# A change to a kernel

A Trainium2 kernel in raw Bass. Each change is traced through the code before it is run; then its result is given, and at the end why.

## The inputs

From the reference program:

~~~python
D_MODEL = 2048
BATCH = 1
SEQ = 256
DEPTH = 1
MOBA_HEADS = 8
MOBA_HEAD_DIM = 128
MOBA_WIDTH = MOBA_HEADS * MOBA_HEAD_DIM
MOBA_BLOCK = 256
MOBA_TOPK = 3
MOBA_Q_CHUNK = 64
PARTIAL_ROPE_DIM = MOBA_HEAD_DIM // 4
MLA_HEADS = 8
MLA_NOPE_DIM = 128
MLA_ROPE_DIM = 64
MLA_V_DIM = 128
MLA_Q_RANK = 512
MLA_KV_RANK = 256
MLA_WIDTH = MLA_HEADS * MLA_V_DIM
MLA_Q_BLOCK = 128
ROPE_THETA = 500000.0
D_FF = -(-8 * D_MODEL // (3 * 256)) * 256
EPS = 1e-6
N_BRANCHES = 2
IN_SIZES = (MOBA_WIDTH, MOBA_WIDTH, MOBA_WIDTH, MLA_Q_RANK, MLA_KV_RANK, MLA_ROPE_DIM, N_BRANCHES * D_MODEL)
IN_COLS = sum(IN_SIZES)
N_MIXERS = 4
HEAD_DIM = 64
N_HEADS = D_MODEL // HEAD_DIM
N_KV_HEADS = N_HEADS // 4
GQA_GROUP = N_HEADS // N_KV_HEADS
WINDOW = 128
Q_BLOCK = 128
DIFF_HEADS = D_MODEL // (2 * HEAD_DIM)
DIFF_V_DIM = 2 * HEAD_DIM
HGRN_HEAD_DIM = 128
HGRN_HEADS = D_MODEL // HGRN_HEAD_DIM
HGRN_CHUNK = 64
IDX_HEADS = 16
IDX_DIM = 64
TOPK_MAX = 256
D_FF_2 = 5632
CONV_WIDTH = 3
def setup_inputs(seed=0):
    out = dict(first_inputs(seed))
    for name, value in second_inputs(seed + 1).items():
        if name != "x":
            out[name + "_2"] = value
    return out
def setup_inputs(seed=0):
    import zlib
    import numpy as np
    out = dict(_drawn_inputs(seed))
    spreads = {}
    factors = {'attn_norm': 4.994, 'q_norm': 8.0, 'kv_norm': 7.242, 'swa_sinks_2': 3.174, 'ffn_norm': 8.0}
    for name, (base, spread) in spreads.items():
        noise = np.random.default_rng([zlib.crc32(name.encode()), seed]).standard_normal(out[name].shape)
        drawn = base * np.exp(spread * noise) if base else spread * noise
        out[name] = __import__('jax').numpy.asarray(drawn.astype(out[name].dtype))
    for name, factor in factors.items():
        out[name] = (out[name] * factor).astype(out[name].dtype)
    return out
~~~

## The kernel

This version passes the check below. Parts that the changes do not touch are left out, as marked.

~~~python
import math
from contextlib import ExitStack
import numpy as np
import concourse.bass as bass
from concourse import mybir
F32 = mybir.dt.float32
F32R = mybir.dt.float32r
BF16 = mybir.dt.bfloat16
I32 = mybir.dt.int32
ALU = mybir.AluOpType
ACT = mybir.ActivationFunctionType
AX = mybir.AxisListType.X
P = 128
D = 2048
S = 256
KT = D // P
FF = 5632
NF = FF // 512
FT = FF // P
# ... lines 20 to 25 left out
SUMS = (0, 1, 2)
PLAIN = (3, 4, 5, 6, 7)
NS = len(SUMS)
DU = ((4, 8, 12), (4, 8, 12, 16, 5, 9))
NU = len(DU[0]) + len(DU[1])
EXP = (4, 8, 12, 16, 5, 9)
VU = ((0, 1, 2, 3, 4, 5), (1, 2, 3, 4, 5, 6, 7))
VW = ((3, 3, 3, 3, 3, 3), (3, 3, 3, 3, 3, 4, 3))
VFIRST = (10, 3)
VCLOSE = ((20, 20), (21, 18))
VROWS = (0, 1, 2, 3, 4, 5, 6, 7)
VROW = (0, 1, 2, 3, 4, 5, 1, 2, 3, 4, 5, 6, 7)
VTILES = 5
# ... lines 39 to 45 stand in the diff
    def product(stage, weight, cols, kt, k_from=0, groups=None):
        for g in groups or range(len(cols)):
            c, n = cols[g]
            for k in range(k_from, kt, 2):
                rows.append((stage, g, k, min(2, kt - k), n, weight, c))
    n4 = [(512 * i, 512) for i in range(4)]
    gates = [(3904 + D * ab + 512 * n, 512) for n in range(4) for ab in range(2)]
    product("c", "w_in", [(3072, 512), (3584, 320)], KT)
    product("qkv", "w_in", [(512 * i, 512) for i in range(6)], KT)
    product("g", "w_in", gates, KT, 0, range(4))
    product("uq", "w_uq", [(384 * i, 384) for i in range(4)], 4)
# ... lines 57 to 77 left out
    for k0, k1 in ((0, 8), (8, 12), (12, 14), (14, 16)):
        product("post", "swa_w_out_2", n4, k1, k0, [0, 1])
# ... lines 80 to 84 left out
    for kind, i, p in last_steps():
        for j in ((i,) if kind == "w" else (i, i + 1) if kind == "c" else ()):
            rows.append(("dn2", j, 2 * p, 2, 512, "ffn_w_down_2", 512 * j))
# ... lines 88 to 130 left out
def down_chunks(chunks, stage="dn"):
# ... lines 132 to 187 left out
    slot, before, used = [], [], {}
# ... lines 189 to 195 left out
    slot, before, load, used, loads = [0] * END, [None] * END, [0] * END, {}, {}
# ... lines 197 to 201 left out
        elif t in units:
# ... lines 203 to 206 left out
        before[t] = used[z][1] if z in used else None
# ... lines 208 to 214 left out
def groups_of(chunks):
    first, last, order = {}, {}, []
# ... lines 217 to 221 left out
        last[g] = t
    banks, before, rank, users = {}, {}, {}, {}
# ... lines 224 to 230 left out
        banks[g] = (2 * g[1], 2 * g[1] + 1) if g[0] == "dn2" else ((0, 1) if n % 2 == 0 else (2, 3))
        before[g] = users.get(banks[g])
        users[banks[g]] = g
    for g in sorted(before, key=lambda z: last[z]):
        for half in (1, 0) if g[0] == "up" else (0, 1):
# ... lines 236 to 290 left out
    for v, ends in enumerate(([OUT + 8 * (i + 1) for i in range(4)], (down[37], down[41], down[75], IN2))):
# ... lines 292 to 404 left out
def side_banks(steps, down):
    bank, before, last, n, free2 = {}, {}, {}, 0, []
# ... lines 407 to 437 left out
        self.eng, self.seen = eng, {}
    def wait_ge(self, sem, value):
        assert value > 0
        if value > self.seen.get(sem.name, 0):
            self.seen[sem.name] = value
            self.eng.wait_ge(sem, value)
def build(nc, A):
    ctx = ExitStack()
    with ctx:
# ... lines 447 to 453 left out
        def sems(names):
            return [ctx.enter_context(nc.semaphore("s_" + n)) for n in names.split()]
# ... lines 456 to 461 left out
        X = sb("X", [P, 2, D])
# ... lines 463 to 477 left out
        QT = at("QT", rH, 15360, [8, S])
        KTt = at("KTt", rH, 17408, [8, S])
        V = at("V", rH, 19456, [2, 1024])
        QR = at("QR", rH, 21504, [4, S])
        KR = at("KR", rW, 2304, [2, S])
# ... lines 483 to 507 left out
        C = at("C", rW, 2056, [3, S])
        KH = at("KH", rH, 0, [8, S], F32R)
        KL = at("KL", rH, 2048, [8, S], F32R)
        MG = at("MG", rH, 0, [2, D])
# ... lines 512 to 522 left out
        MG2 = at("MG2", rT, 0, [2, D])
# ... lines 524 to 527 left out
        LG = at("LG", rT, 4096, [2, 512])
        DG = at("DG", rC, 0, [2, P])
        NAT = at("NAT", rN, 0, [2, 1024])
        GB = at("GB", rN, 0, [D])
# ... lines 532 to 540 left out
        SS = sb("SS", [P, 9, 8])
        MEAN = sb("MEAN", [P, 9, 2])
# ... lines 543 to 555 left out
        RI = RP[:, :, :].rearrange("p t s -> p (t s)")
        R = RI.rearrange("p (s t) -> p t s", t=2)
        rs_x, rs_q, rs_kv, rs_2, rs_3, rs_4, rs_5, rs_6, rs_7, rs_34 = (RS[:, i, :] for i in range(10))
        bank = [ctx.enter_context(nc.psum_tensor(f"bank{i}", [P, 512], F32)) for i in range(8)]
        lines = nc.dram_tensor("bias_lines", [32, 384], F32)
        scales = nc.dram_tensor("scale_line", [P, 2], F32)
        l_raw = sems("raw0 raw1 raw2 raw3")
        s_cast, s_lo, s_mm, s_half, s_emptyA, s_emptyV = sems("cast lo mm half emptyA emptyV")
        s_cast0, s_lo0 = sems("cast0 lo0")
        l_xt = sems("fill0 fill1 fill2 fill3 fill4 fill5 fill6 fill7")
        l_raw += l_xt[:2 * NS]
        l_x = sems("x0 x1 x2 x3")
        l_ident, l_mask, l_freq, l_pos, l_gains, l_tb, l_oh, l_ng, l_sk = sems(
            "ident mask freq pos gains tb oh ng sk")
        l_cw, l_lines, l_gf, l_g1, l_g3, l_bt0, l_bt1, l_out = sems("cw lines gf g1 g3 bt0 bt1 out")
        s_sq, s_red, s_mean, s_rs, s_rs34, s_mhalf = sems("sq red mean rs rs34 mhalf")
        s_pf, s_ang, s_nn, s_sin, s_trig, s_gfn, s_biasmm, s_biasln = sems(
            "pf ang nn sin trig gfn biasmm biasln")
        s_ropep, s_rope, s_krdup = sems("ropep rope krdup")
        s_thi, s_T, s_Ttr = sems("thi T Ttr")
        s_ctr, s_chi, s_C, s_kz, s_krtr, s_kr = sems("ctr chi C kz krtr kr")
        s_qktr, s_qk, s_uqtr, s_uq, s_mktr, s_mk = sems("qktr qk uqtr uq mktr mk")
        s_yhi, s_Y, s_mtr, s_mhi, s_M, s_htr, s_H = sems("yhi Y mtr mhi M htr H")
        s_xs, s_xsum, s_exhi, s_ex, s_snap, s_sum, s_silu, s_hd, s_fhi, s_F = sems(
            "xs xsum exhi ex snap sum silu hd fhi F")
        s_wsum, s_fold = sems("wsum fold")
        s_ta, s_tb, s_tc = sems("sumA sumB sumC")
        s_score, s_msk, s_max, s_neg, s_exp, s_rcp, s_prob, s_ptr, s_pt, s_pv, s_y = sems(
            "score msk max neg exp rcp prob ptr pt pv y")
        s_sig, s_mix, s_xb = sems("sig mix xb")
        s_dupA, s_ktr, s_khi, s_k, s_qtr, s_qhi, s_q = sems("dupA ktr khi k qtr qhi q")
        s_psc, s_pbias, s_pmax, s_psink, s_pneg, s_pexp, s_psum, s_prcp, s_ppv = sems(
# ... lines 588 to 594 stand in the diff
        work = weight_steps(chunks)
        slot, slot_before = ring_slots(work)
        rslot, raw_before, raw_load = raw_slots(chunks)
        step_of = {(kind, t): u for u, (kind, t) in enumerate(work)}
        upto = [0] + [step_of["w", t] + 1 if ("w", t) in step_of else None for t in range(END)]
        stands = {u: t for u, (kind, t) in enumerate(work) if kind in "wCc"}
        loads = weight_loads(chunks)
        forms = form_order(chunks)
        table = unit_table()
        down_at = {st: down_chunks(chunks, st) for st in ("dn", "dn2")}
        form_rank = {p: r for r, (p, _) in enumerate(forms)}
# ... lines 606 to 621 left out
        def two(z):
            return z.rearrange("p (b n) -> p b n", b=2)
# ... lines 624 to 634 left out
        def rows_free(r):
            return s_mm, unit_steps(NU + max(m for m, x in enumerate(VROW) if x == r))["h"] + 1
# ... lines 637 to 640 left out
        XS0, XSUM0, EX0, SNAP0, FOLD0, MG0 = 2 * NS + 2, 4 * NS + 24, NS + 6, 2 * NF + 2, 16, 4
        def merged(t, i):
            return MG2[:, t, 512 * i:512 * (i + 1)]
        def hi_at(u):
            return whi[:, slot[u], :] if slot[u] < RING else WX[:, 0, :]
        def lo_at(u):
            return wlo[:, slot[u], :] if slot[u] < RING else WX[:, 1, :]
        def whole(u):
            kind, t = work[u]
# ... lines 650 to 657 left out
        def parted(z, src):
            return two(z) if len(src.shape) == 3 else z[:, 0:src.shape[-1]]
        def ahead(u, c):
            return c < len(work) and c <= u + RING and (slot_before[c] is None or slot_before[c] < u)
        first, last, order, banks, bank_before, emptied = groups_of(chunks)
# ... lines 663 to 669 left out
        for i in range(2, 6):
            side_bank["qtr", i, 0] = banks["in2", i // 2 + 2][i % 2]
            side_before["qtr", i, 0] = None
        for i in range(4):
            side_bank["ppv", i, 0] = banks["in2", 2][i % 2]
# ... lines 675 to 692 left out
        def emptied_at(g, half):
            by, value = emptied[g + (half,)]
            return (s_emptyA if by == "A" else s_emptyV), value
# ... lines 696 to 751 left out
        def sync_program(eng):
            sp = Seat(eng)
            def fetch(t):
                _, _, k0, a, n, name, c = chunks[t]
                if t in units and raw_before[t] < DN:
                    sp.wait_ge(s_mm, upto[DN])
                elif t in units and t >= DN2 and raw_before[t] < DN2:
                    sp.wait_ge(s_mm, upto[DN2])
# ... lines 760 to 787 left out
            for t in range(2):
                for c in range(4):
# ... lines 790 to 795 left out
                    xs = slice(512 * c, 512 * (c + 1))
                    eng.dma_start(out_v[:, t, xs], X[:, t, xs]).then_inc(l_out, 16)
            sp.wait_ge(l_out, 128)
        def gpsimd_program(eng):
# ... lines 800 to 837 left out
            po.wait_ge(s_mm, unit_steps(6)["h"] + 1)
            for z in range(2):
                po.wait_ge(*emptied_at(("up", NF - 1), z))
            eng.dma_start(GB[:, :], bass.AP(A["final_norm"].tensor, 0, [[0, P], [1, D]])).then_inc(l_gf, 16)
            row_rstd(4)
            po.wait_ge(s_mm, upto[IN2])
# ... lines 844 to 855 left out
            eng.dma_start(GB[:, :], bass.AP(A["norm_g_2"].tensor, D, [[0, P], [1, D]])).then_inc(l_g1, 16)
            heads_low(range(8, 16))
            row_rstd(6)
            po.wait_ge(s_mg, 4)
            sem, value = emptied_at(("post", 1), 1)
            po.wait_ge(sem, value)
            row_rstd(7)
            po.wait_ge(l_R, 16)
            eng.dma_start(GB[:, :], bass.AP(A["norm_g_2"].tensor, 3 * D, [[0, P], [1, D]])).then_inc(l_g3, 16)
            for t in range(2):
                po.wait_ge(s_mean, 9 + t)
                eng.tensor_tensor(RS[:, 8, t:t + 1], MEAN[:, 8, t:t + 1], MHALF[:, 0:1], ALU.pow).then_inc(s_rs, 1)
        def scalar_program(eng):
# ... lines 869 to 872 left out
            def square(src, r, col):
                if squares[0]:
                    ac.wait_ge(s_sq, squares[0])
                squares[0] += 1
                eng.activation(JK[:, 0:src.shape[-1]], src, ACT.Square,
                               accum_out=SS[:, r, col:col + 1]).then_inc(s_sq, 1)
            def cast(u):
# ... lines 880 to 891 left out
                if slot_before[u] is not None:
                    ac.wait_ge(s_mm, slot_before[u] + 1)
                src = whole(u)
                if u == 0:
                    n = chunks[0][4]
                    eng.copy(hi_at(0)[:, 0:n], src[:, 0:n]).then_inc(s_cast0, 1)
                    eng.copy(hi_at(0)[:, n:2 * n], src[:, n:2 * n]).then_inc(s_cast, 1)
                    return
                eng.copy(parted(hi_at(u), src), src).then_inc(s_cast, 1)
# ... lines 901 to 905 left out
            def empty(g):
                st, i = g
                b = [bank[z] for z in banks[g]]
                if st not in ("post", "rest", "dn2"):
                    ac.wait_ge(s_mm, upto[last[g] + 1])
                if st == "c":
# ... lines 912 to 916 left out
                    for t in range(2):
                        ac.wait_ge(*emptied_at(g, t))
                        square(nv[:, t, 0:(512, 256)[i]], 1 + i, t)
# ... lines 920 to 954 left out
                elif st in ("a", "b"):
                    gg = G[:, i, 0 if st == "a" else 1, :, :]
                    for t in range(2):
                        ac.wait_ge(*emptied_at(("g", 2 * i + (st == "b")), t))
# ... lines 959 to 974 left out
                        copy(nv[:, t, :], b[t][:, :], rs_34[:, t:t + 1]).then_inc(s_emptyA, 1)
                elif st == "part":
                    ac.wait_ge(s_mm, upto[PART])
                    for t in range(2):
                        copy(PR[:, i - 2, t, :], b[t][:, :]).then_inc(s_emptyA, 1)
                elif st == "post":
                    for t in range(2):
                        if t == 0:
                            ac.wait_ge(s_half, main_no[g] + 1)
                        else:
                            ac.wait_ge(s_mm, upto[last[g] + 1])
# ... lines 986 to 991 stand in the diff
                    for t in range(2):
                        ac.wait_ge(*emptied_at(g, t))
                        square(PR[:, i - 2, t, :], 6, 4 * t + i)
            def side(name, i, t):
                if name == "trig":
                    if i == 4:
                        ac.wait_ge(s_ang, 11)
                        eng.activation(sn, ang, ACT.Sin, bias=0.0, scale=1.0).then_inc(s_sin, 1)
                        ac.wait_ge(s_nn, 7)
                        eng.activation(cs, nn, ACT.Sin, bias=0.0, scale=1.0).then_inc(s_sin, 1)
                elif name == "sqx":
                    ac.wait_ge(l_x[i], 16)
                    for z in range(2):
                        square(X[:, z, 512 * i:512 * i + 512], 0, 4 * z + i)
# ... lines 1006 to 1023 left out
                elif name == "exp":
                    ac.wait_ge(s_neg, i + 1)
                    s, a = S1[:, i % 4, :], AS[:, i % 6, :]
                    for z, (lo, hi) in enumerate(((0, P), (P, 384))):
                        eng.activation(s[:, lo:hi], s[:, lo:hi], ACT.Exp, bias=a[:, 2 + z:3 + z], scale=1.0,
# ... lines 1029 to 1049 left out
                elif name == "ysplit":
                    ac.wait_ge(s_y, 2 * i + 2)
                    ac.wait_ge(s_mm, upto[G2 if i < 3 else BR])
# ... lines 1053 to 1059 left out
                elif name == "sqr":
                    for z in range(2):
                        ac.wait_ge(*emptied_at(("out" if i < 4 else "dn", i % 4), z))
                        square(X[:, z, 512 * (i % 4):512 * (i % 4 + 1)], 3 + i // 4, 4 * z + i % 4)
                elif name == "Tsp":
                    ac.wait_ge(s_Ttr, i + 1)
                    ac.wait_ge(s_mm, upto[(OUT, DN, PART)[i // 8]])
                    if 12 <= i < 16:
                        ac.wait_ge(s_mm, unit_steps(NU - 1)["h"] + 1)
                    if i >= 22:
                        ac.wait_ge(s_mg, 4)
# ... lines 1071 to 1089 left out
                elif name == "snap":
                    f, j = divmod(i, 2)
                    ends = ("C", num["gate", f, SUMS[-1]]), ("B", num["gate", f, SUMS[2]])
                    ac.wait_ge(s_mm, step_of[ends[j]] + 1)
                    if f:
                        ac.wait_ge(*emptied_at(("gate", f - 1) if j == 0 else ("up", f - 1), 0))
                    copy(ST[:, j, :], bank[6][:, :]).then_inc(s_snap, 1)
                elif name == "silu":
                    ac.wait_ge(s_rs, 4)
                    for z in range(2):
                        ac.wait_ge(*emptied_at(("gate", i), z))
                        eng.activation(SG[:, z, :], SG[:, z, :], ACT.Silu, scale=rs_2[:, z:z + 1]).then_inc(s_silu, 1)
                elif name == "hsp":
                    ac.wait_ge(s_htr, i + 1)
                    if i == 0:
                        ac.wait_ge(s_mm, upto[FFN])
                    copy(HF[:, 2 * i:2 * i + 2, :].rearrange("p a s -> p (a s)"),
                         bank[side_bank["htr", i, 0]][:, :]).then_inc(s_H, 1)
                elif name == "form":
                    p = forms[i][0]
                    ac.wait_ge(s_H, p + 1)
                    ac.wait_ge(s_mm, upto[DN - 4])
                    copy(HI[:, 2 * p:2 * p + 2, :], HF[:, 2 * p:2 * p + 2, :]).then_inc(s_fhi, 1)
                elif name == "xb":
                    ac.wait_ge(s_xsum, 4 * NS + 4 * i + 4)
                    if i < 4:
                        ac.wait_ge(s_mm, upto[DN])
                        ac.wait_ge(*emptied_at(("up", NF - 1), 0))
                        if i == 1:
                            ac.wait_ge(s_htr, 2 * NF)
                    else:
                        ac.wait_ge(s_mm, unit_steps(i - 1)["h"] + 1)
                    copy(exd_of(i)[0][:, :, :], XD[i > 3][:, :, :]).then_inc(s_exhi, 1)
                elif name == "fsnap":
                    ac.wait_ge(s_mm, unit_steps((2, NU - 1)[i])["h"] + 1)
                    if i:
                        ac.wait_ge(s_fold, 8)
                    copy(SD[:, 0, :], bank[4][:, :]).then_inc(s_snap, 1)
                elif name == "vb":
# ... lines 1129 to 1131 left out
                    elif i:
                        ac.wait_ge(s_H2, FT)
                    copy(rows_of(i)[0], VS[:, :, :]).then_inc(s_exhi, 1)
                elif name == "vsnap":
                    ac.wait_ge(s_mm, unit_steps((NU + len(VU[0]), len(table))[i] - 1)["h"] + 1)
                    copy(merged(0, 2 * i), bank[4 - 4 * i][:, :]).then_inc(s_snap, 1)
# ... lines 1138 to 1141 left out
                elif name == "kcp":
                    ac.wait_ge(s_ktr, i + 1)
                    ac.wait_ge(s_mm, upto[IN2])
# ... lines 1145 to 1239 left out
        def vector_program(eng):
# ... lines 1241 to 1283 left out
            def empty(g):
# ... lines 1285 to 1319 left out
                elif st in ("out", "dn"):
                    for t in range(2):
                        xs = X[:, t, 512 * i:512 * (i + 1)]
# ... lines 1323 to 1376 left out
            def sum_of(i, t):
                g = ("dn2", i)
                if t == 0:
                    ve.wait_ge(s_half, main_no[g] + 1)
                else:
                    ve.wait_ge(s_mm, upto[last[g] + 1])
                ve.wait_ge(s_snap, SNAP0 + i // 2 + 1)
                ve.wait_ge(s_fold, FOLD0 + 4 * (i // 2) + 4)
                m = merged(t, i)
                eng.tensor_tensor(m, bank[banks[g][t]][:, :], m, ALU.add).then_inc(s_emptyV, 1)
# ... lines 1387 to 1448 left out
            def side(name, i, t):
# ... lines 1450 to 1517 left out
                elif name == "ysplit":
                    for h in (2 * i, 2 * i + 1):
                        ve.wait_ge(s_yhi, h + 1)
                        hi, lo = y_parts(h)
                        eng.tensor_tensor(lo, YF[:, h, :], hi.bitcast(F32), ALU.subtract).then_inc(s_Y, 1)
                elif name == "msp":
                    b = bank[side_bank["mtr", i, 0]]
                    for z in range(2):
                        ve.wait_ge(s_mhi, 2 * i + 2)
                        kk = 2 * (i % 2) + z
# ... lines 1528 to 1551 left out
                elif name == "ex2":
                    ve.wait_ge(s_exhi, i + 1)
                    hi, lo = (z.rearrange("p a s -> p (a s)") for z in ex_of(i))
# ... lines 1555 to 1618 left out
                elif name == "xc":
                    ve.wait_ge(s_exhi, NS + i + 1)
                    hi, lo = exd_of(i)
# ... lines 1622 to 1641 left out
                elif name == "fold0":
                    xs = X[:, 0, 1024 * i:1024 * i + 512]
# ... lines 1644 to 1646 left out
                elif name == "fold1":
                    xs = X[:, 1, 1024 * i:1024 * i + 512]
# ... lines 1649 to 1652 left out
                elif name == "fold2":
                    xs = X[:, 0, 1024 * i + 512:1024 * i + 1024]
# ... lines 1655 to 1657 left out
                elif name == "fold3":
                    xs = X[:, 1, 1024 * i + 512:1024 * i + 1024]
# ... lines 1660 to 1684 left out
                elif name == "vc":
                    ve.wait_ge(s_exhi, EX0 + i + 1)
                    hi, lo = rows_of(i)
# ... lines 1688 to 1692 left out
                elif name == "vfold1":
                    ve.wait_ge(s_fold, FOLD0 + 4 * i + 1)
                    eng.tensor_tensor(merged(1, 2 * i), bank[6 - 4 * i][:, :], merged(0, 2 * i + 1),
                                      ALU.add).then_inc(s_fold, 1)
                elif name == "vfold2":
                    m = merged(0, 2 * i + 1)
                    ve.wait_ge(s_fold, FOLD0 + 4 * i + 2)
                    eng.tensor_tensor(m, bank[7 - 4 * i][:, :], m, ALU.add).then_inc(s_fold, 1)
                elif name == "vfold3":
                    ve.wait_ge(s_fold, FOLD0 + 4 * i + 2)
                    eng.tensor_tensor(merged(1, 2 * i + 1), bank[7 - 4 * i][:, :], merged(1, 2 * i),
                                      ALU.add).then_inc(s_fold, 1)
# ... lines 1705 to 1707 left out
                elif name == "between":
# ... lines 1709 to 1711 left out
                    ve.wait_ge(s_sq, SQ[4])
                    for z in range(2):
                        xs = X[:, z, 512 * i:512 * (i + 1)]
# ... lines 1715 to 1730 left out
                elif name == "psoft":
# ... lines 1732 to 1737 left out
                    else:
                        ve.wait_ge(s_mm, upto[IN2])
# ... lines 1740 to 1767 left out
                elif name == "pprob":
# ... lines 1769 to 1774 left out
                    for z, (lo, hi) in enumerate(PAIR_PARTS[:2]):
                        scaled(s[:, lo:hi], s[:, lo:hi], a[:, 12 + z:13 + z]).then_inc(s_pprobV, 1)
                elif name == "ppcp":
                    for z, (lo, hi) in enumerate(((0, 512), (512, 768))):
                        ve.wait_ge(s_pptA, 2 * i + 1 + z)
                        eng.tensor_tensor(PL[i % 2][:, lo:hi], bank[side_bank["pptr", i, z]][:, 0:hi - lo],
                                          PH[:, i % 2, lo:hi].bitcast(F32), ALU.subtract).then_inc(s_pptV, 1)
                elif name == "py":
                    o = bank[side_bank["ppv", i, 0]]
                    for z in range(2):
                        ve.wait_ge(s_yt, 2 * i + 2)
                        p = slice(64 * z, 64 * z + 64)
                        eng.tensor_tensor(YS[p, i % 2, :], o[p, S * z:S * z + S], YS[p, i % 2, :], ALU.add).then_inc(s_ys, 1)
                elif name == "gain":
                    cs_ = slice(512 * i, 512 * (i + 1))
                    for z in range(2):
                        ve.wait_ge(*emptied_at(("rest", i), z))
                        ve.wait_ge(l_g1, 16)
                        eng.tensor_tensor(MG[:, z, cs_], PR[:, i - 2, z, :], GB[:, cs_], ALU.mult).then_inc(s_mg, 1)
# ... lines 1794 to 1797 left out
                elif name == "conv0":
                    st, f = conv_bank(i)
                    b, u, cc = bank[banks[st][f]], U[:, i % 4, :], C[:, i % 3, :]
# ... lines 1801 to 1803 left out
                    ve.wait_ge(l_R, 16)
# ... lines 1805 to 1807 left out
                    eng.tensor_tensor(u[:, 2:258].rearrange("p (t s) -> p t s", t=2),
                                      cc.rearrange("p (t s) -> p t s", t=2), R, ALU.mult).then_inc(s_cv1, 1)
# ... lines 1810 to 1838 left out
            for u in range(len(work)):
                t = stands.get(u)
                first_empties = t == last["rest", 3]
# ... lines 1842 to 1850 left out
                    c += 1
                if t is None:
                    continue
                if t + 2 < 8:
                    first_T(t + 2)
                if not first_empties:
                    for g in empties[t]:
                        empty(g)
                for name, i in steps[t]:
                    if name != "sum":
                        side(name, i, t)
# ... lines 1862 to 1879 stand in the diff
            def last_gain(t):
                ve.wait_ge(l_g3, 16)
                ve.wait_ge(*emptied_at(("dn2", 3), t))
                eng.tensor_tensor(LG[:, t, :], merged(t, 3), GB[:, 1536:D], ALU.mult).then_inc(s_mg, 1)
            def output(t, c):
                xs = slice(512 * c, 512 * (c + 1))
                ve.wait_ge(s_rs, 9 + t)
                ve.wait_ge(s_mg, MG0 + 2 * c + t + 1)
                eng.scalar_tensor_tensor(out=X[:, t, xs], in0=merged(t, c) if c < 3 else LG[:, t, :], scalar=rs_7[:, t:t + 1],
                                         in1=X[:, t, xs], op0=ALU.mult, op1=ALU.add).then_inc(s_fin, 1)
            def diagonal(t):
                ve.wait_ge(s_rs, 9 + t)
                eng.tensor_scalar(DG[:, t, :], ident[:, :], rs_7[:, t:t + 1], None, ALU.mult).then_inc(s_krdup, 1)
            sum_of(3, 0)
            last_gain(0)
            ending(0)
            ending_of_three()
# ... lines 1897 to 1904 stand in the diff
                output(1, c)
        def tensor_program(eng):
            pe = Seat(eng)
            def operand(st, k):
                if st in ("c", "qkv", "g"):
                    pe.wait_ge(s_T, k + 1)
                    return Th[:, k, :], Tl[:, k, :]
                if st == "uq":
                    pe.wait_ge(s_C, k + 1)
                    return CTh[:, k, :], CTl[:, k, :]
                if st == "ukv":
                    pe.wait_ge(s_C, 4 + k + 1)
                    return CTh[:, 4 + k, :], CTl[:, 4 + k, :]
                if st in ("a", "b"):
                    h = k + (8 if st == "b" else 0)
                    pe.wait_ge(s_Y, h + 1)
                    return y_parts(h)
                if st == "out":
                    pe.wait_ge(s_M, k + 1)
                    return MT[:, k // 4, 0, k % 4, :], MT[:, k // 4, 1, k % 4, :]
                if st in ("gate", "up"):
                    pe.wait_ge(s_T, 16 + k + 1)
                    return Th[:, k, :], Tl[:, k, :]
                if st == "in2":
                    pe.wait_ge(s_T, 32 + k + 1)
                    return Th[:, k, :], Tl[:, k, :]
                if st in ("part", "post", "rest"):
                    pe.wait_ge(s_Y2, k + 1)
                    return YH[:, k, :], YL[:, k, :]
                assert st == "dn2"
                pe.wait_ge(s_H2, k + 1)
                return Hh[:, k, :], Hl[:, k, :]
            begun = set()
            def begins(g, half):
# ... lines 1939 to 1941 left out
                if g[0] == "dn2" and g[1] < 2:
                    pe.wait_ge(s_cv0, 84)
                elif g == ("dn2", 2) and half == 0:
                    pe.wait_ge(s_snap, SNAP0 + 1)
                elif g[0] == "dn2":
                    pe.wait_ge(s_fold, FOLD0 + (1 if g[1] == 2 else (2, 4)[half]))
                elif bank_before[g]:
                    pe.wait_ge(*emptied_at(bank_before[g], half))
# ... lines 1950 to 1957 left out
            def stream_unit(u):
                kind, t = work[u]
                n = units[t][0]
                st, i, p = table[n]
                k, b0 = 2 * p, 0 if (st, i) == ("dn2", 2) else 4
                left, right = (st, i), (st, i + 1)
                opens, ends = p == (DU if st == "dn" else VU)[i // 2][0], p == (DU if st == "dn" else VU)[i // 2][-1]
                hi, lo = two(hi_at(u)), two(lo_at(u))
                def rows(k, half):
                    parts = hidden(k) if st == "dn" else operand(st, k)
                    return tuple(z[:, half * P:(half + 1) * P] for z in parts)
                def sums_of_rows(z):
                    if st == "dn2":
# ... lines 1971 to 1985 left out
                for b, (g, half, (lh, ll)) in enumerate(products):
                    if g is None and opens and st == "dn2":
                        pe.wait_ge(*((s_cv0, 88) if b0 else emptied_at(("dn2", half // 2), half % 2)))
                    elif g is None and opens and half in down_free[i // 2]:
                        pe.wait_ge(*side_freed(down_free[i // 2][half]))
                    o = bank[half] if g is None else bank[banks[g][half]]
                    eng.matmul(o[:, :], lh, hi[:, b, :], start=g is None and opens, stop=False)
                    eng.matmul(o[:, :], lh, lo[:, b, :], start=False, stop=False)
                    mm = eng.matmul(o[:, :], ll, hi[:, b, :], start=False, stop=g is None and ends)
                mm.then_inc(s_mm, 1)
            def stream_sums(u):
                kind, t = work[u]
# ... lines 1998 to 2003 left out
                hi, lo = two(hi_at(u)), two(lo_at(u))
                def rows(k, half):
                    ts = slice(half * P, (half + 1) * P)
                    return Th[:, k, ts], Tl[:, k, ts]
# ... lines 2008 to 2020 left out
                for b, (g, half, (lh, ll)) in enumerate(products):
                    if g:
                        fresh = begins(g, half)
                        o = bank[banks[g][half]]
# ... lines 2025 to 2033 left out
                    eng.matmul(o[:, :], lh, hi[:, b, :], start=fresh, stop=False, skip_group_check=chain)
                    eng.matmul(o[:, :], lh, lo[:, b, :], start=False, stop=False, skip_group_check=chain)
                    mm = eng.matmul(o[:, :], ll, hi[:, b, :], start=False, stop=read, skip_group_check=chain)
                mm.then_inc(s_mm, 1)
            def stream(u):
                t = work[u][1]
                st, i, k0, a, n, _, _ = chunks[t]
                g = (st, i)
                hi = hi_at(u)[:, 0:a * n].rearrange("p (a n) -> p a n", a=a)
                lo = lo_at(u)[:, 0:a * n].rearrange("p (a n) -> p a n", a=a)
# ... lines 2044 to 2047 left out
                ends = last[g] == t
                opens = st == "up" and t == num["up", i, PLAIN[0]]
                for ts_ in ((0,), (1,)) if ends or opens else ((0, 1),):
                    if opens and ts_ == (1,):
                        pe.wait_ge(s_sum, 2 * i + 2)
                    for kk in range(a):
                        if u == 0 and kk == 1:
                            pe.wait_ge(s_lo, 1)
                        lh, ll = hidden(k0 + kk) if st == "dn" else operand(st, k0 + kk)
                        stop = ends and kk == a - 1
                        for half in ts_:
                            start, chain = begins(g, half), st == "up" and half == 1
                            o, ts = bank[banks[g][half]][:, 0:n], slice(half * P, (half + 1) * P)
                            eng.matmul(o, lh[:, ts], hi[:, kk, :], start=start, stop=False, skip_group_check=chain)
                            eng.matmul(o, lh[:, ts], lo[:, kk, :], start=False, stop=False, skip_group_check=chain)
                            mm = eng.matmul(o, ll[:, ts], hi[:, kk, :], start=False, stop=stop, skip_group_check=chain)
                    if ends and ts_ == (0,):
                        mm.then_inc(s_half, 1)
                mm.then_inc(s_mm, 1)
            def stream_last(ends):
                g = ("dn2", 3)
                for half in range(2):
                    o, ts = bank[banks[g][half]], slice(half * P, (half + 1) * P)
                    for u in ends:
# ... lines 2072 to 2077 stand in the diff
                            eng.matmul(o[:, :], lh[:, ts], lo[:, kk, :], start=False, stop=False)
                            mm = eng.matmul(o[:, :], ll[:, ts], hi[:, kk, :], start=False, stop=k0 + kk == FT - 1)
                        if half == 1:
                            mm.then_inc(s_mm, 1)
                        elif u == ends[-1]:
                            mm.then_inc(s_half, 1)
            def stream_t(u):
                t = work[u][1]
                st, i, k0, a, n, _, _ = chunks[t]
                g = (st, i)
                hi = hi_at(u).rearrange("p (a n) -> p a n", a=a)
                lo = lo_at(u).rearrange("p (a n) -> p a n", a=a)
                pe.wait_ge(s_lo, u + 1)
                if first[g] == t:
                    no = wide_no[g]
                    if no == 0:
                        for z in (2, 3):
                            for half in range(2):
                                pe.wait_ge(*emptied_at(("rest", z), half))
                    elif no == 1:
# ... lines 2098 to 2101 left out
                for kk in range(a):
                    k = k0 + kk
                    pe.wait_ge(s_T, 48 + k + 1)
                    for f in range(4):
                        o, fs = bank[banks[g][f]], slice(f * P, (f + 1) * P)
                        eng.matmul(o[:, :], hi[:, kk, fs], TT[:, k, :, :].rearrange("p a s -> p (a s)"),
                                   start=k == 0, stop=False)
                        mm = eng.matmul(o[:, 0:S], lo[:, kk, fs], Th[:, k, :], start=False, stop=k == KT - 1)
                mm.then_inc(s_mm, 1)
# ... lines 2111 to 2117 left out
            def side(name, i):
# ... lines 2119 to 2124 left out
                elif name == "ctr":
                    b = take("ctr", i)
                    nv = halves(nat_of(i // 2))
                    pe.wait_ge(*emptied_at(("c", i // 2), 1))
# ... lines 2129 to 2147 left out
                elif name == "score":
# ... lines 2149 to 2156 left out
                    for t, (o, n) in enumerate(((0, P), (P, S))):
                        ts = slice(t * P, (t + 1) * P)
                        mm = eng.matmul(b[:, o:o + n], QT[:, h, ts], KTt[:, h, 0:n], start=True, stop=i < 8)
                        if i >= 8:
                            mm = eng.matmul(b[:, o:o + n], QR[:, h // 2, ts], KR[:, h % 2, 0:n], start=False, stop=True)
                    mm.then_inc(s_score, 1)
# ... lines 2163 to 2168 left out
                elif name == "pv":
# ... lines 2170 to 2172 left out
                    for half in range(2):
                        pe.wait_ge(*emptied_at(g, half))
# ... lines 2175 to 2177 left out
                elif name == "uqtr":
                    b = take("uqtr", i)
                    n4 = halves(nat_of(i // 2))[:, :, 0:384].rearrange("p t (h e) -> p t h e", h=2)
                    for half in range(2):
                        pe.wait_ge(*emptied_at(("uq", i // 2), half))
# ... lines 2183 to 2191 left out
                elif name == "mktr":
                    b = take("mktr", i)
                    nv = ukv_nat(i).rearrange("p t (h e) -> p t h e", h=2)
                    for half in range(2):
                        pe.wait_ge(*emptied_at(("ukv", i), half))
# ... lines 2197 to 2208 left out
                elif name == "Ttr":
                    b = take("Ttr", i)
                    for z in range(2):
                        c = (2 * (i % 8) + z) * P
                        for t in range(2):
                            if i < 16:
                                pe.wait_ge(*emptied_at(("out" if i < 8 else "dn", i % 8 // 2), t))
                            elif i < 18:
                                pe.wait_ge(s_upd, 2 * (i - 16) + t + 1)
                            else:
                                pe.wait_ge(s_upd, UPD_AT[(i - 16) // 2][t])
# ... lines 2220 to 2230 left out
                elif name == "ktr":
                    b = take("ktr", i)
                    for half in range(2):
                        pe.wait_ge(*emptied_at(("in2", 0), half))
# ... lines 2235 to 2239 left out
                elif name == "qtr":
# ... lines 2241 to 2243 left out
                    for half in range(2):
                        pe.wait_ge(*emptied_at(("in2", 1 if c == 0 else c + 2), half))
# ... lines 2246 to 2250 left out
                elif name == "pscore":
# ... lines 2252 to 2255 left out
                    for t, n in ((0, P), (1, S)):
                        b0 = take("pscore", i, t)
                        for h in range(2):
                            o, q = b0[:, h * n:(h + 1) * n], QP[:, e, h, t * P:(t + 1) * P]
                            eng.matmul(o, q, KH[:, g, 0:n], start=True, stop=False)
                            mm = eng.matmul(o, q, KL[:, g, 0:n], start=False, stop=True)
# ... lines 2262 to 2274 left out
                elif name == "ppv":
# ... lines 2276 to 2282 left out
                    for z, pt in enumerate((PH[:, i % 2, :], PL[i % 2][:, :])):
                        eng.matmul(o[:, :], v0, pt[:, 0:512], start=z == 0, stop=False)
                        mm = eng.matmul(late, v1, pt[:, 512:768].rearrange("p (h n) -> p h n", h=2), start=False, stop=z == 1)
                    mm.then_inc(s_ppv, 1)
                elif name == "busy":
                    b = take("busy", i)
                    for _ in range(18):
                        mm = eng.matmul(b[:, 0:P], ident[:, :], ident[:, :], start=True, stop=True)
# ... lines 2291 to 2394 left out
~~~

## The check

Each version is built for the chip and then run in the instruction-level simulator with its race detector on. The run must end, and the outputs must be finite and agree with the reference within bounds. A version can fail by a data race, a semaphore race, a deadlock, NaN or inf, wrong values, a read of memory that it has not written, or a refusal by the build. The simulator fills memory that was never written with NaN and refuses most reads of bytes that still belong to an earlier tile.

## Change 1, to the kernel above

~~~diff
--- before.py
+++ after.py
@@ -39,7 +39,7 @@
 LAST = 4
 QKV, G1, UQ, UKV, G2, BR, OUT, FFN = 16, 64, 96, 104, 108, 140, 172, 204
 DN, IN2, PART, POST, REST, FF2, DN2, END = 380, 468, 516, 524, 540, 548, 724, 812
-SQ = (8, 10, 12, 20, 28, 36, 44, 52, 60)
+SQ = (8, 10, 12, 20, 28, 36, 44, 52, 61)
 SQ_WIDTH = (D, 512, 256, D, D, D, D, D, D)
 def weight_chunks():
     rows = []
@@ -588,7 +588,7 @@
             "psc pbias pmax psink pneg pexp psum prcp ppv")
         s_pprobV, s_pprobA, s_pptr, s_pptA, s_pptV, s_yt, s_ys, s_yhi2, s_Y2 = sems(
             "pprobV pprobA pptr pptA pptV yt ys yhi2 Y2")
-        s_mg, s_upd, s_busy, l_line, l_R = sems("mg upd busy line R")
+        s_mg, s_upd, s_busy, l_line, l_R, s_quart = sems("mg upd busy line R quart")
         s_uz, s_cva, s_cv0, s_cv1, s_cv2, s_cv3, s_cv4, s_sg2, s_hid, s_h2hi, s_H2, s_fin = sems(
             "uz cva cv0 cv1 cv2 cv3 cv4 sg2 hid h2hi H2 fin")
         chunks = weight_chunks()
@@ -986,6 +986,12 @@
                         square(b[t][:, :], 6, 4 * t + i)
                 elif st == "dn2":
                     for t in range(2):
+                        if (i, t) == (3, 1):
+                            ac.wait_ge(s_quart, 2)
+                            square(merged(1, 3)[:, 0:256], 2, 2)
+                            ac.wait_ge(*emptied_at(g, 1))
+                            square(merged(1, 3)[:, 256:512], 8, 7)
+                            continue
                         ac.wait_ge(*emptied_at(g, t))
                         square(merged(t, i), 8, 4 * t + i)
                 elif st == "rest":
@@ -1862,18 +1868,23 @@
             reds = 8
             def ending_of_three():
                 m = MEAN[:, 8, 1:2]
-                ve.wait_ge(s_sq, SQ[8] - 1)
+                ve.wait_ge(s_sq, SQ[8] - 2)
                 eng.reduce_sum(m, SS[:, 8, 4:7], AX).then_inc(s_red, 1)
                 ve.wait_ge(s_red, reds + 2)
                 eng.tensor_scalar(m, m, 1.0 / SQ_WIDTH[8], EPS, ALU.mult, ALU.add).then_inc(s_red, 1)
             def ending(t):
                 m = MEAN[:, 8, t:t + 1]
-                ve.wait_ge(s_sq, SQ[8] - 1 + t)
                 if t == 1:
+                    ve.wait_ge(s_sq, SQ[8] - 1)
                     ve.wait_ge(s_red, reds + 3)
+                    eng.scalar_tensor_tensor(out=m, in0=SS[:, 2, 2:3], scalar=1.0 / SQ_WIDTH[8], in1=m, op0=ALU.mult,
+                                             op1=ALU.add).then_inc(s_red, 1)
+                    ve.wait_ge(s_sq, SQ[8])
+                    ve.wait_ge(s_red, reds + 4)
                     eng.scalar_tensor_tensor(out=m, in0=SS[:, 8, 7:8], scalar=1.0 / SQ_WIDTH[8], in1=m, op0=ALU.mult,
                                              op1=ALU.add).then_inc(s_mean, 1)
                     return
+                ve.wait_ge(s_sq, SQ[8] - 2)
                 eng.reduce_sum(m, SS[:, 8, 0:4], AX).then_inc(s_red, 1)
                 ve.wait_ge(s_red, reds + 1)
                 eng.tensor_scalar(m, m, 1.0 / SQ_WIDTH[8], EPS, ALU.mult, ALU.add).then_inc(s_mean, 1)
@@ -1897,8 +1908,20 @@
             diagonal(0)
             for c in range(3):
                 output(0, c)
-            sum_of(3, 1)
-            last_gain(1)
+            g, m, o = ("dn2", 3), merged(1, 3), bank[banks["dn2", 3][1]]
+            for n, xs in enumerate((slice(0, 256), slice(256, 512))):
+                if n == 0:
+                    ve.wait_ge(s_quart, 1)
+                else:
+                    ve.wait_ge(s_mm, upto[last[g] + 1])
+                ve.wait_ge(s_fold, FOLD0 + 8)
+                eng.tensor_tensor(m[:, xs], o[:, xs], m[:, xs], ALU.add).then_inc(s_emptyV if n else s_quart, 1)
+                if n == 0:
+                    ve.wait_ge(s_quart, 2)
+                    ve.wait_ge(l_g3, 16)
+                    eng.tensor_tensor(LG[:, 1, xs], m[:, xs], GB[:, 1536:1792], ALU.mult)
+            ve.wait_ge(*emptied_at(g, 1))
+            eng.tensor_tensor(LG[:, 1, 256:512], m[:, 256:512], GB[:, 1792:D], ALU.mult).then_inc(s_mg, 1)
             ending(1)
             diagonal(1)
             for c in range(1, 4):
@@ -2072,6 +2095,16 @@
                         k0 = chunks[work[u][1]][2]
                         hi, lo = two(hi_at(u)), two(lo_at(u))
                         pe.wait_ge(s_lo, u + 1)
+                        if half == 1 and u == ends[-1]:
+                            for xs in (slice(0, 256), slice(256, 512)):
+                                for kk in range(2):
+                                    lh, ll = operand("dn2", k0 + kk)
+                                    eng.matmul(o[:, xs], lh[:, ts], hi[:, kk, xs], start=False, stop=False)
+                                    eng.matmul(o[:, xs], lh[:, ts], lo[:, kk, xs], start=False, stop=False)
+                                    mm = eng.matmul(o[:, xs], ll[:, ts], hi[:, kk, xs], start=False,
+                                                    stop=xs.start > 0 and k0 + kk == FT - 1)
+                                mm.then_inc(s_mm if xs.start else s_quart, 1)
+                            continue
                         for kk in range(2):
                             lh, ll = operand("dn2", k0 + kk)
                             eng.matmul(o[:, :], lh[:, ts], hi[:, kk, :], start=False, stop=False)
~~~

### Trace

1. The diff, hunk by hunk.
 - `SQ[8]` goes from 60 to 61, a count on `s_sq`.
 - A new semaphore `s_quart` is created.
 - Scalar `empty` for ("dn2", 3), t = 1 becomes two squares, into `SS[:, 2, 2]` and `SS[:, 8, 7]`.
 - `ending_of_three` and `ending` get new `s_sq` and `s_red` values and one extra accumulation.
 - The Vector tail replaces `sum_of(3, 1)` and `last_gain(1)` by two column halves of `merged(1, 3)`, `LG[:, 1, :]` and the bank of half 1.
 - `stream_last` splits the final chunk of half 1 into columns 0:256 and 256:512, with increments on `s_quart` and `s_mm`.

2. Squares count. Row 8 used eight squares, 53 to 60. Now i = 0, 1, 2 give six, reaching 58. (3, 0) gives 59, the new quarter gives 60 and the last 61. `square` waits for the previous value of its own counter, so the order is fixed if groups come in order. `ending(0)` waits for 59 and reads `SS[:, 8, 0:4]`, whose last entry is number 59. `ending_of_three` waits for 59 and reads columns 4:7, done by 58. The extra step waits for 60 before `SS[:, 2, 2:3]`, and the final step waits for 61 before `SS[:, 8, 7:8]`. All agree.

3. Is `SS[:, 2, 2]` somebody else's? Row 2 receives `square(nv[:, t, 0:(512, 256)[i]], 1 + i, t)` with t = 0, 1, so columns 0 and 1. Column 2 lies inside the `[P, 9, 8]` tensor. The printed lines show no other writer. The mean of row 2 stands in omitted lines and belongs to a much earlier stage, so a late write to column 2 cannot reach it.

4. `s_red`. With `reds = 8`, `ending(0)` raises it to 9 and waits for 9; its second operation goes to `s_mean`. `ending_of_three` raises it to 10, waits for 10, raises it to 11. `ending(1)` waits for `reds + 3` = 11, its new operation raises it to 12, and it waits for 12 before reading `m` again. Each read-after-write on `m` has its semaphore, which the Trainium skill asks for even within the Vector engine.

5. `s_quart` values. PE raises it to 1 after the six matmuls of columns 0:256. Vector waits for 1, adds, and raises it to 2. Vector then waits for 2 before its `LG` product, and Scalar waits for 2 before its square. Can a different increment satisfy the wait for 1? Vector's own increment follows that wait, so only PE can. The values have one meaning each, and no cycle arises: PE waits on neither of them.

6. `s_mm` count in `stream_last`. For half 1 the earlier chunks each still do `mm.then_inc(s_mm, 1)`. The last does it once, at `xs.start` = 256, and `continue` skips the old increment. One per chunk, so `upto[last[g] + 1]` keeps its value. The half 0 branch with `s_half` is untouched.

7. Waits lost with `sum_of(3, 1)`. It waited for `s_snap` at SNAP0 + 2, and for `s_fold` at FOLD0 + 8. The second is kept; the first was already met in `sum_of(3, 0)`, earlier on Vector. `l_g3` is waited for again. The second half waits for `emptied_at(g, 1)` before reading `m[:, 256:512]`.

8. `LG[:, 1, 0:256]` is written without an increment. `output(1, 3)` reads the whole `LG[:, 1, :]` after waiting for `s_mg` at MG0 + 8, which the later product of columns 256:512 raises. The Trainium skill gives Vector a strict FIFO queue, with one operation behind another, so the later product's completion covers the earlier one. This suspicion is left minor.

9. Now the bank. `banks[g] = (2 * g[1], 2 * g[1] + 1) if g[0] == "dn2"` gives (6, 7) for ("dn2", 3), and half 1 is bank 7, [P, 512] F32, which is one full 2 KiB bank. Both column halves of the split lie in bank 7: bytes 0 to 1023 and bytes 1024 to 2047 of each partition.
 PE's last trip: six matmuls to `o[:, 0:256]`, the sixth raising `s_quart`; then six matmuls to `o[:, 256:512]` issued at once, with no wait beyond an `operand` wait already satisfied.
 Vector: `ve.wait_ge(s_quart, 1)`, then `tensor_tensor(m[:, xs], o[:, xs], ...)` reads bank 7 on all 128 partitions.
 Does anything order that read against the second six matmuls? PE waits for nothing from Vector there, and Vector waits only for the first six. `s_fold` at FOLD0 + 8 is long past. So the read and the writes are free to coincide.

10. Do disjoint columns save it? The Trainium skill's PSUM page says that a TensorE write and a VectorE read in the same bank and quadrant at once raise `PSUM_COLLISION`, disjoint columns included, and that the guard must be by bank × quadrant, not by address. Here every quadrant is shared. At 256 columns each, six matmuls occupy at least about 640 ns warm, and the read is released at their start, so the overlap is wide rather than marginal. The former code never met this: `sum_of(3, 1)` waited for `s_mm` at the group's end, and half 0's read on `s_half` touches bank 6 while PE fills bank 7.

11. Also at that place: the first six matmuls carry `stop=False`, since `stop` needs `xs.start > 0`, so Vector reads columns of a group not yet marked ended. The PSUM page says hardware permits a synchronised read of a partial sum mid-group, and columns 0:256 are final by then. This is not a value fault; its weight with a builder check is unknown.

12. Weighing. The counters close, the new slot in `SS` is free, and no deadlock or wrong sum appears. What remains is Vector's read of bank 7 columns 0:256, unordered against PE's writes to columns 256:512 of the same bank. It is met on practically every schedule, and a race detector that holds PSUM by bank should report it. The forecast is a PSUM bank conflict, that is, a data race.

Verdict before the run: it fails with a data race (chance of passing: 13 in 100).

### Result

The version failed with a data race.

~~~text
PsumBankConflict: PSUM bank conflict (core 0): DVE READ(bank7) and the earlier PE WRITE(bank7) both use PSUM bank 7, partitions 0-31, and nothing orders them: the earlier instruction is PE instruction #11087 and engine DVE is only synchronized with PE instructions through #11081.
Prior Instruction I-23692 :  PE Matmult out=[dt.float32@bank7_set+256:[[512, 128], [1, 256]]] in=[dt.float32r@whi_set+1792:[[3072, 128], [1, 256]], dt.float32r@Hl_83_set+11136:[[11264, 128], [1, 128]]] start_tensor_calc=False stop_tensor_calc=True tile_size=(128, 128) tile_position=(0, 0)  update:S[s_mm]++1
Current Instruction I-11038 : DVE TensorTensor wait:S[s_quart]>=1 out=[dt.float32@MG2_104_set+3584:[[4096, 128], [1, 256]]] in=[dt.float32@bank7_set:[[512, 128], [1, 256]], dt.float32@MG2_104_set+3584:[[4096, 128], [1, 256]]] op=AluOpType.add  update:S[s_quart]++1
~~~

## Trying a fix

Step 9 found it. PE #11081 is the sixth matmul, which raises `s_quart`; #11087, six later, is the `s_mm` matmul on `bank7_set+256`. The patch must order those later six after Vector's read, so PE waits for the `s_quart` value 2 that this read already raises.

~~~diff
--- before.py
+++ after.py
@@ -2098,4 +2098,6 @@
                         if half == 1 and u == ends[-1]:
                             for xs in (slice(0, 256), slice(256, 512)):
+                                if xs.start:
+                                    pe.wait_ge(s_quart, 2)
                                 for kk in range(2):
                                     lh, ll = operand("dn2", k0 + kk)
~~~

PE writes columns 256:512 only after Vector's first add has left bank 7, and Vector's second read still waits for `s_mm`. No count changes. The new risk is a cycle: before that add, Vector needs half 0, squares through 59 and earlier gains, none of which appears to need the final `s_mm` increment. The unmarked `LG` write or the mid-group read could still be refused, though both look sound. Chance of passing: 87 in 100.

The patched version stopped with an error in the simulator.

~~~text
RuntimeError: Attempt to read from psum tensor bank7 but that data is in the middle of an accumulation group. 
~~~

### A second try, on top of the first

The first fault no longer shows: the run stops on one it hid, the `stop=False` that step 11 of the trace left open. In the first six matmuls `stop=xs.start > 0 and ...` is never true, so bank 7's group is still open when Vector's first add reads columns 0:256; with PE now held at `s_quart` 2, nothing closes it first. The simulator refuses that read, though the columns are final. The sixth matmul must therefore carry the stop. `ppv` stops on its `late` operand, and `stream_t` on 256 of 512 columns, so a stop likely closes the bank's whole group. The later six, with `start=False`, then need what the "up" chain of half 1 uses to continue sums after a stop: `skip_group_check`. The wait from the first try must stay.

~~~diff
--- before.py
+++ after.py
@@ -2102,8 +2102,10 @@
                                 for kk in range(2):
                                     lh, ll = operand("dn2", k0 + kk)
-                                    eng.matmul(o[:, xs], lh[:, ts], hi[:, kk, xs], start=False, stop=False)
-                                    eng.matmul(o[:, xs], lh[:, ts], lo[:, kk, xs], start=False, stop=False)
+                                    eng.matmul(o[:, xs], lh[:, ts], hi[:, kk, xs], start=False, stop=False,
+                                               skip_group_check=xs.start > 0)
+                                    eng.matmul(o[:, xs], lh[:, ts], lo[:, kk, xs], start=False, stop=False,
+                                               skip_group_check=xs.start > 0)
                                     mm = eng.matmul(o[:, xs], ll[:, ts], hi[:, kk, xs], start=False,
-                                                    stop=xs.start > 0 and k0 + kk == FT - 1)
+                                                    stop=k0 + kk == FT - 1, skip_group_check=xs.start > 0)
                                 mm.then_inc(s_mm if xs.start else s_quart, 1)
                             continue
~~~

The stop now falls on the matmul that raises `s_quart`, so Vector reads a closed group, and PE resumes only at `s_quart` 2. The stop does not clear the written bits and `start=False` keeps them, so columns 256:512 still accumulate. The risk is that resuming a group opened without `skip_group_check` is handled differently from the "up" chain. Waits and counts are unchanged. Chance of passing: 82 in 100.

The patched version passed the check.

The run confirms both mends together: PE's later six matmuls wait for Vector's first read of bank 7, and that read meets a closed group. The conflict is cured, not hidden, though the patched version was not run on a chip. Those six can no longer overlap that read; the column split stays. `skip_group_check` was taken from the "up" chain, whose lines in `stream_sums` are partly left out, and no run tested it alone. How far a stop reaches was inferred, in part from `late`, whose definition is left out. The second try alters only the stop and `skip_group_check`: a stop has no observable effect on hardware, so this part answers the simulator's check and mends no fault of a chip.

## Why change 1 failed

By the Trainium skill's PSUM page, engines must be kept apart by bank × quadrant, disjoint columns included. Before the change, Vector's wait for the group's last `s_mm` kept its read behind every write to that bank.

The simulator's second rule is separate: it refuses a read of data in an accumulation group that is still open, even where the columns read are final.

The skill page says a chip raises `PSUM_COLLISION` and colliding reads mostly return wrong data, so overlap would do harm there (not run).

The trace in hindsight. The forecast was right. Steps 9 and 10 decided it: one bank, six more matmuls after the signal, and no wait back from Vector. The run does not show the wide overlap of step 10: the message reports only that nothing orders the two accesses. Step 11 saw the open group and left its weight with a check unknown; once the conflict was ordered, the simulator refused that read. The skill page allows a synchronised read mid-group on hardware, so the refusal speaks for the simulator. Step 3 rested on left-out lines for the row 2 mean, and step 8 on inference from queue order; the patched version keeps both places as they were, and passes. Step 1 is wrong in one point: `ending_of_three` still waits for 59 on `s_sq`, and its `s_red` values do not change; the new values and the extra accumulation are in `ending`.

To carry over. When a change splits a PSUM tile by columns so that one engine reads the finished part early, check whether TensorE still writes the other columns of that bank, since order must be kept per bank × quadrant, not per column; then check that the accumulation group is closed before the early read, which the simulator demands.
